# Moving the steady-state output stores of a hand-synchronised GELU-gate kernel to the GpSimd DMA queue, with their own completion semaphores

A Trainium2 kernel in Tile, reviewed for correctness before it was run.

## The reference

~~~python
import numpy as np
from scipy.special import erf
def setup_inputs():
    batch, seq, dim = (32, 512, 2048)
    return {'x': np.random.randn(batch, seq, dim).astype(np.float32)}
def reference(x: np.ndarray) -> np.ndarray:
    half_dim = x.shape[-1] // 2
    x1, x2 = (x[..., :half_dim].copy(), x[..., half_dim:].copy())
    gelu_x1 = 0.5 * x1 * (1 + erf(x1 / np.sqrt(2)))
    return (gelu_x1 * x2).astype(np.float32)
import numpy as _np_drawn
_drawn = setup_inputs
def setup_inputs():
    _np_drawn.random.seed(182683824)
    return _drawn()
~~~

## The kernel before

This version passed the check below.

~~~python
from contextlib import ExitStack
import concourse.bass as bass
import concourse.tile as tile
from concourse import bass_utils, mybir
from concourse._compat import with_exitstack
GELU = mybir.ActivationFunctionType.Gelu
@with_exitstack
def kernel_body(
    ctx: ExitStack,
    tc: tile.TileContext,
    x: bass.AP,
    out: bass.AP,
):
    nc = tc.nc
    P = nc.NUM_PARTITIONS
    x_flat = x.flatten_outer_dims()
    out_flat = out.flatten_outer_dims()
    n_rows, dim = x_flat.shape
    half = dim // 2
    R = 8
    x_t = x_flat.rearrange("(n p r) d -> n p r d", p=P, r=R)
    o_t = out_flat.rearrange("(n p r) d -> n p r d", p=P, r=R)
    n_tiles = x_t.shape[0]
    x_bufs = [nc.alloc_sbuf_tensor(f"x{k}_tile", [P, R, dim], x.dtype) for k in range(2)]
    o_bufs = [nc.alloc_sbuf_tensor(f"o{k}_tile", [P, R, half], out.dtype) for k in range(2)]
    first = [nc.alloc_semaphore(f"first{j}") for j in range(2)]
    ready = [nc.alloc_semaphore(f"ready{k}") for k in range(2)]
    gelu_done = nc.alloc_semaphore("gelu_done")
    mul_done = nc.alloc_semaphore("mul_done")
    tail_stored = nc.alloc_semaphore("tail_stored")
    n = {sem.name: 0 for sem in [*first, *ready, gelu_done, mul_done, tail_stored]}
    def counted(ins, sem, by):
        ins.then_inc(sem, by)
        n[sem.name] += by
    def load(i, rows, sem):
        ins = nc.sync.dma_start(out=x_bufs[i % 2][:, rows, :], in_=x_t[i][:, rows, :])
        counted(ins, sem, 16)
        return ins
    def store(queue, i, rows, sem):
        queue.wait_ge(mul_done, n[mul_done.name])
        counted(
            queue.dma_start(out=o_t[i][:, rows, :], in_=o_bufs[i % 2][:, rows, :]), sem, 16
        )
    for ins in (
        load(0, slice(0, 4), first[0]),
        load(0, slice(4, 8), first[1]),
        load(1, slice(0, 8), ready[1]),
    ):
        tc.no_tile_sem_insts.add(ins.ins.name)
    tc.close()
    tc.compile()
    for i in range(n_tiles):
        k = i % 2
        last = i == n_tiles - 1
        pieces = i == 0 or last
        steps = ((0, 2), (2, 4), (4, 8)) if pieces else ((0, 5), (5, 8))
        for lo, hi in steps:
            rows = slice(lo, hi)
            if i == 0 and lo % 4 == 0:
                nc.scalar.wait_ge(first[lo // 4], 16)
            elif lo == 0:
                nc.scalar.wait_ge(ready[k], n[ready[k].name])
            counted(
                nc.scalar.activation(
                    out=o_bufs[k][:, rows, :], in_=x_bufs[k][:, rows, :half], func=GELU
                ),
                gelu_done,
                1,
            )
            nc.vector.wait_ge(gelu_done, n[gelu_done.name])
            counted(
                nc.vector.tensor_mul(
                    out=o_bufs[k][:, rows, :],
                    in0=o_bufs[k][:, rows, :],
                    in1=x_bufs[k][:, rows, half:],
                ),
                mul_done,
                1,
            )
            if pieces and hi % 4 == 0:
                if last:
                    store(nc.sync, i, slice(hi - 4, hi), tail_stored)
                else:
                    store(nc.scalar, i, slice(hi - 4, hi), ready[k])
        if not pieces:
            if i == n_tiles - 2:
                store(nc.sync, i, slice(0, R), tail_stored)
            else:
                store(nc.scalar, i, slice(0, R), ready[k])
        if i + 2 < n_tiles:
            nc.sync.wait_ge(mul_done, n[mul_done.name])
            load(i + 2, slice(0, R), ready[k])
    nc.scalar.drain()
    for sem in (*first, *ready):
        nc.scalar.sem_clear(sem)
    nc.vector.drain()
    nc.vector.sem_clear(gelu_done)
    nc.sync.sem_clear(mul_done)
    nc.sync.wait_ge(tail_stored, n[tail_stored.name]).then_inc(
        tail_stored, -n[tail_stored.name]
    )
_INS = ['x']
_OUTS = [((32, 512, 1024), 'float32')]
def kernel(**inputs):
    import numpy as _np
    import concourse.bacc as _bacc
    import concourse.tile as _tile
    from concourse import mybir as _mybir
    from concourse.bass_utils import run_bass_kernel_spmd as _run
    nc = _bacc.Bacc("TRN2", target_bir_lowering=False, num_devices=1)
    arrays, args = {}, []
    for name in _INS:
        a = _np.ascontiguousarray(inputs[name])
        if a.dtype.kind in "iu":
            a = a.astype(_np.int64)
        arrays[f"in_{name}_dram"] = a
        args.append(nc.dram_tensor(f"in_{name}_dram", a.shape, _mybir.dt.from_np(a.dtype), kind="ExternalInput").ap())
    for i, (shape, dtype) in enumerate(_OUTS):
        dt = _mybir.dt.from_np(_np.dtype(dtype))
        args.append(nc.dram_tensor(f"out_{i}_dram", shape, dt, kind="ExternalOutput").ap())
    with _tile.TileContext(nc) as tc:
        kernel_body(tc, *args)
    r = _run(nc, [arrays], core_ids=[0])
    got = tuple(r.results[0][f"out_{i}_dram"] for i in range(len(_OUTS)))
    return got[0]
~~~

## The change

The kernel streams 16 tiles of 1024 rows through two input and two output buffers, applying GELU on ScalarE to the first half of each row and multiplying by the second half on VectorE. The change takes the stores of tiles 0 to 13 off the ScalarE queue and issues them from GpSimd, so that ScalarE no longer waits on `mul_done` between activations. Store completion moves from the shared `ready[k]` to a new pair `stored[k]`, which ScalarE awaits before it overwrites an output buffer. At the end GpSimd waits for its stores and clears the two new semaphores.

~~~diff
--- before.py
+++ after.py
@@ -27,9 +27,13 @@
     ready = [nc.alloc_semaphore(f"ready{k}") for k in range(2)]
     gelu_done = nc.alloc_semaphore("gelu_done")
     mul_done = nc.alloc_semaphore("mul_done")
     tail_stored = nc.alloc_semaphore("tail_stored")
-    n = {sem.name: 0 for sem in [*first, *ready, gelu_done, mul_done, tail_stored]}
+    stored = [nc.alloc_semaphore(f"stored{k}") for k in range(2)]
+    n = {
+        sem.name: 0
+        for sem in [*first, *ready, *stored, gelu_done, mul_done, tail_stored]
+    }
     def counted(ins, sem, by):
         ins.then_inc(sem, by)
         n[sem.name] += by
     def load(i, rows, sem):
@@ -59,8 +63,10 @@
             if i == 0 and lo % 4 == 0:
                 nc.scalar.wait_ge(first[lo // 4], 16)
             elif lo == 0:
                 nc.scalar.wait_ge(ready[k], n[ready[k].name])
+            if lo == 0 and n[stored[k].name]:
+                nc.scalar.wait_ge(stored[k], n[stored[k].name])
             counted(
                 nc.scalar.activation(
                     out=o_bufs[k][:, rows, :], in_=x_bufs[k][:, rows, :half], func=GELU
                 ),
@@ -80,22 +86,25 @@
             if pieces and hi % 4 == 0:
                 if last:
                     store(nc.sync, i, slice(hi - 4, hi), tail_stored)
                 else:
-                    store(nc.scalar, i, slice(hi - 4, hi), ready[k])
+                    store(nc.gpsimd, i, slice(hi - 4, hi), stored[k])
         if not pieces:
             if i == n_tiles - 2:
                 store(nc.sync, i, slice(0, R), tail_stored)
             else:
-                store(nc.scalar, i, slice(0, R), ready[k])
+                store(nc.gpsimd, i, slice(0, R), stored[k])
         if i + 2 < n_tiles:
             nc.sync.wait_ge(mul_done, n[mul_done.name])
             load(i + 2, slice(0, R), ready[k])
     nc.scalar.drain()
     for sem in (*first, *ready):
         nc.scalar.sem_clear(sem)
     nc.vector.drain()
     nc.vector.sem_clear(gelu_done)
+    for sem in stored:
+        nc.gpsimd.wait_ge(sem, n[sem.name])
+        nc.gpsimd.sem_clear(sem)
     nc.sync.sem_clear(mul_done)
     nc.sync.wait_ge(tail_stored, n[tail_stored.name]).then_inc(
         tail_stored, -n[tail_stored.name]
     )
~~~

## The check

The check is the build for the chip, then a run in the instruction-level simulator with its race detector on. The run must end, and the outputs must be finite and agree with the reference within bounds. The ways it can end:

A. it passes
B. a data race: two accesses to the same memory (SBUF, PSUM or DRAM) that nothing orders, a PSUM bank conflict among them
C. a semaphore race: a wait that different increments can meet, or an increment or clear that is not ordered with a wait and can change what the wait sees
D. deadlock or hang: instructions wait on each other for ever, whether the build finds the cycle, the simulator stops, or the run times out
E. NaN or inf turns up in an output or on the way
F. wrong values: finite, but they differ from the reference by more than the check allows
G. a read of memory that was never written or still holds another tile's data, or an access out of bounds
H. the build refuses the kernel: no space, an operand or instruction that the hardware rules do not allow, or a check of the builder such as low-precision accumulation
I. the chip stops the program with an error

## The review, before the run

**Shape and space.** There are 16384 flat rows, P=128 and R=8, so `n_tiles` is 16. Two x buffers of 64 KiB and two o buffers of 32 KiB take 192 KiB per partition, unchanged. The stores are plain fp32 copies, which GpSimd may issue.

**x_bufs.** `load(i + 2, ...)` follows `nc.sync.wait_ge(mul_done, ...)`. That covers the multiply of tile i, which itself followed the activation through `gelu_done`. Safe.

**ready[k].** It now counts loads only. `ready[0]` ends at 7×16=112, awaited at i=14. `ready[1]` ends at 8×16=128, awaited at i=15. Each load is issued after the previous wait on its semaphore has passed, so no two loads mix. The ScalarE clears follow its own last waits. Safe.

**o_bufs reuse.** Activation i+2 rewrites `o_bufs[k]` after `nc.scalar.wait_ge(stored[k], n[stored[k].name])`. Tile 0 puts two stores on `stored[0]`, and the first wait asks for the full 32. Each later store adds 16 only after the earlier total was awaited. VectorE inherits the order through `gelu_done`. No data race here.

**mul_done.** It reaches 3+13×2=29 after tile 13, 31 after tile 14 and 34 at the end. GpSimd's last wait, for 29, leads to store 13. Store 13 raises `stored[1]`, which ScalarE awaits at i=15, before the multiplies that SyncE awaits ahead of its clear. That chain is ordered.

**gelu_done and tail_stored.** VectorE is the only waiter on the first. SyncE awaits 48 on the second and subtracts it. Both are as before.

**stored[k] at the end: least trust.** Two engines wait on these semaphores, and one of them clears:

`nc.gpsimd.wait_ge(sem, n[sem.name])`
`nc.gpsimd.sem_clear(sem)`

- `stored[0]` ends at 32+6×16=128, with its last increments from store 12. ScalarE awaits 128 at i=14.
- `stored[1]` ends at 7×16=112, with its last increments from store 13. ScalarE awaits 112 at i=15.

GpSimd's last store is tile 13. Its stream then goes straight to the final waits, with nothing from tile 14 or 15 in front of them. Reaching 128 shows that store 12 has landed. It does not show that ScalarE has passed its own wait for 128, so wait and clear are unordered.

The timing favours the clear. At i=14 ScalarE first waits on `ready[0]` for load 14. Load 14 (8 MiB) and store 12 (4 MiB) were both released by the multiply of tile 12, and load 14 also queues behind load 13.

After load 13 lands, the two activation pieces and two multiplies of tile 13 take about 13 µs. Load 14 needs at least 19 µs more at 436 GB/s, before counting store traffic. So GpSimd very likely issues store 13, sees `stored[0]` at 128 and clears it while ScalarE is still held on `ready[0]`.

ScalarE then reaches `wait_ge(stored[0], 128)` with the value at 0 and no increment left. VectorE stops on `gelu_done` and SyncE on `mul_done` 31.

If that wait got through, `stored[1]` repeats the problem. Store 13 is half the size of load 15, and both are released by multiply 13. GpSimd can clear 112 before ScalarE leaves `ready[1]`.

The old version cleared `ready` on ScalarE, the engine that waited on it, so program order protected it. The clear of `stored` belongs on ScalarE after its last wait, or behind a GpSimd wait on the final `mul_done` count, with SyncE's `mul_done` clear ordered after that wait.

**C or D.** The root is a clear unordered with a wait, and the detector may name it so. At the moment of the clear, though, every wait already executed on that semaphore is ordered before it. The offending wait comes later and is never met, so the stall should appear first.

**Numerics.** The arithmetic is unchanged.

Chances: A 3%, B 2%, C 33%, D 58%, E 0.5%, F 1%, G 0.5%, H 1.5%, I 0.5%.

Forecast: D

## The result

The version failed with a semaphore race.

~~~text
SemaphoreRace: Activation (I-260) waits for semaphore $107 stored0 >= 128 but is not ordered after Pool (I-291) (cleared it to 0), which can make it false again after Pool (I-243) (incremented it to 128) met it: on hardware the wait may pass before that, after it, or never.
~~~

## The repair

A later version passed the same check. Against the failing version:

~~~diff
--- before.py
+++ after.py
@@ -97,13 +97,10 @@
             nc.sync.wait_ge(mul_done, n[mul_done.name])
             load(i + 2, slice(0, R), ready[k])
     nc.scalar.drain()
-    for sem in (*first, *ready):
+    for sem in (*first, *ready, *stored):
         nc.scalar.sem_clear(sem)
     nc.vector.drain()
     nc.vector.sem_clear(gelu_done)
-    for sem in stored:
-        nc.gpsimd.wait_ge(sem, n[sem.name])
-        nc.gpsimd.sem_clear(sem)
     nc.sync.sem_clear(mul_done)
     nc.sync.wait_ge(tail_stored, n[tail_stored.name]).then_inc(
         tail_stored, -n[tail_stored.name]
~~~

## Which parts matter

Each of these was run through the same check:

- only the part of the repair at lines 100 to 100 (from `for sem in (*first, *ready):`) of the failing version: failed with a semaphore race, as before
- only the part of the repair at lines 104 to 106 (from `for sem in stored:`) of the failing version: passed the check

## Why

**The fault.** `stored[k]` has waiters on two engines, and the engine that clears it is not ordered after the other waiter. ScalarE waits inside the loop:

`nc.scalar.wait_ge(stored[k], n[stored[k].name])`

GpSimd waits and clears after the loop:

`nc.gpsimd.wait_ge(sem, n[sem.name])`
`nc.gpsimd.sem_clear(sem)`

**The count behind the message.** Tile 0 is stored in two pieces, so it adds 32 to `stored[0]`. Tiles 2, 4, 6, 8, 10 and 12 add 16 each, giving 128. The store of tile 12 makes the last increment, which is the message's Pool I-243, "incremented it to 128". ScalarE's only wait for 128 comes at i=14, which is Activation I-260. Pool I-291 is the `sem_clear` of `stored0`.

**What is ordered and what is not.** GpSimd's own wait for 128 puts its clear after the landing of store 12. It says nothing about ScalarE. The last store GpSimd issues is tile 13's, because tiles 14 and 15 are stored by `nc.sync` into `tail_stored`. GpSimd can therefore reach its final wait and clear without anything from trip 14 having run.

ScalarE's wait and GpSimd's clear are both released by the same value, 128, and no line puts one before the other. If the clear comes first, the value is 0 and no increment remains. This is the "may pass before that, after it, or never" of the message.

`stored[1]` has the same form. Seven stores bring it to 112, ScalarE awaits 112 at i=15, and GpSimd clears it on the same value. The message names only `stored0`.

**The repair.** It has two parts, and the part runs separate them.

- Removing the GpSimd loop, `for sem in stored:` with its wait and clear, passed alone. These lines are the fault.
- Adding `*stored` to the ScalarE clear loop while the GpSimd loop stayed failed with a semaphore race, as before. A second clear does not order the first.

The added ScalarE clear is thus not needed for this check. It puts back the reset that the removed loop had performed. Without it `stored0` ends at 128 and `stored1` at 112. The DMA skill page says that a DMA semaphore must be 0 at first use, so a later launch that found those values could pass its first `stored` waits early. That case was not run.

**Cure or silence.** The full repair is a cure. ScalarE is now the only engine that waits on `stored` and the only one that clears it, so program order puts each clear after the last wait. Those last waits, 128 and 112, are the full totals, so every increment has landed before the clear. The removed GpSimd wait was redundant for the same reason: ScalarE already waits for every GpSimd store.

**What the repair leaves alone.** The move of the stores to `nc.gpsimd`, the separate `stored` pair, the store waits on `mul_done` and the o_bufs guard all stay in the version that passes.

**What is not settled.** The message does not say whether, in the simulated run, ScalarE's wait came before or after the clear. It does not show whether the run would have hung without the detector. It also does not show whether `stored1` would have been reported next.

## On a chip

Yes, it could do harm: if GpSimd clears `stored0` before ScalarE has passed its wait for 128, no increment is left and ScalarE waits for ever, with VectorE and SyncE stopped behind it. This rests on the code and on the tool's words "on hardware the wait may pass before that, after it, or never"; the architecture page states that the engines run independently and synchronise only through semaphores. How often the clear would win on a chip was not run.

## The review in hindsight

The review found the cause and chose the wrong letter. It named the pair of lines, the totals 128 and 112, the waits at i=14 and i=15, and the missing order: "It does not show that ScalarE has passed its own wait for 128, so wait and clear are unordered." Its first proposed place for the clear, ScalarE after its last wait, is what the repair does.

The step that went wrong is "The offending wait comes later and is never met, so the stall should appear first." It rested on the timing estimate, which did not show that the wait is never met in the simulated run. The message covers a wait that may be met "before that, after it, or never".

The timing estimate argued which outcome was likelier. The finding itself needed no timing, and the wording of C, a clear that is not ordered with a wait, already described it.

## What to carry to other kernels

When a change gives a semaphore a second waiting engine, look for the clear and ask what orders it after every wait, including those on other engines. A clearing engine's own wait for the final count proves that the increments have landed, not that another waiter has passed, unless one of the counted increments itself follows that waiter's wait, as on `mul_done` here. Program order on the clearing engine covers that engine's own waits alone. The repair here could lean on it because ScalarE became the sole waiter and its last waits asked for the full totals. Where another engine also waits, check what orders that wait, and each increment, before the clear. When a wait and a clear have no order between them, the race detector may report that before any stall shows.
